# A change to a kernel

A Trainium2 kernel in Tile. Each change is traced through the code before it is run; then its result is given, and at the end why.

## The inputs

From the reference program:

~~~python
D_MODEL = 2048
BATCH = 1
SEQ = 256
DEPTH = 2
GRID_W = 64
CTX_LEN = 256
EPS = 1e-6
ROPE_BASE = 10000.0
D_A = 512
N_BLK_A = 8
BLK_A = D_A // N_BLK_A
CONV_A = 4
LRU_C = 8.0
N_HEADS_B = 4
HEAD_DIM_B = 128
D_B = N_HEADS_B * HEAD_DIM_B
CONV_B = 4
CHUNK_B = 64
N_Q_HEADS_C = 8
N_KV_HEADS_C = 2
HEAD_DIM_C = 128
D_Q_C = N_Q_HEADS_C * HEAD_DIM_C
D_KV_C = N_KV_HEADS_C * HEAD_DIM_C
Q_BLOCK = 128
D_MIX = D_A + D_B + D_Q_C
IN_SIZES = (D_A, D_A, 3 * D_B, D_B, 2 * N_HEADS_B, 2 * N_HEADS_B, D_Q_C, D_KV_C, D_KV_C, D_Q_C)
D_IN = sum(IN_SIZES)
kernel_name = 'hybrid_rglru_gdn_gqa_prefix_trunk'
_drawn_inputs = setup_inputs
def setup_inputs(seed: int = 0) -> dict:
    key = jax.random.key(seed)
    ks = jax.random.split(key, 24)
    f32 = jnp.float32
    L, D = DEPTH, D_MODEL
    def nrm(k, shape, s):
        return jax.random.normal(k, shape, f32) * s
    def gain(k, shape):
        return 1.0 + 0.02 * jax.random.normal(k, shape, f32)
    u = jax.random.uniform(ks[14], (L, 2, D_A), f32, 0.9, 0.999)
    s = u ** (1.0 / LRU_C)
    lam_a = jnp.log(s) - jnp.log1p(-s)
    a_log_b = jnp.log(jax.random.uniform(ks[16], (L, 2, N_HEADS_B), f32, 1.0, 16.0))
    dt = jnp.exp(jax.random.uniform(ks[17], (L, 2, N_HEADS_B), f32, math.log(1e-3), math.log(1e-1)))
    dt_bias_b = dt + jnp.log(-jnp.expm1(-dt))
    return {
        'x': nrm(ks[0], (BATCH, SEQ, D), 1.0),
        'c': nrm(ks[1], (BATCH, D), 1.0),
        'ctx': nrm(ks[2], (BATCH, CTX_LEN, D), 1.0),
        'c_ctx': nrm(ks[3], (D,), 1.0),
        'norm_g': gain(ks[4], (L, D)),
        'w_mod': nrm(ks[5], (L, D, 3 * D), 0.5 * D ** -0.5),
        'b_mod': nrm(ks[6], (L, 3 * D), 0.02),
        'w_in': nrm(ks[7], (L, D, D_IN), D ** -0.5),
        'conv_a_w': nrm(ks[8], (L, CONV_A, D_A), CONV_A ** -0.5),
        'conv_a_b': nrm(ks[9], (L, D_A), 0.02),
        'w_ra': nrm(ks[10], (L, 2, N_BLK_A, BLK_A, BLK_A), BLK_A ** -0.5),
        'b_ra': nrm(ks[11], (L, 2, D_A), 0.02),
        'w_ia': nrm(ks[12], (L, 2, N_BLK_A, BLK_A, BLK_A), BLK_A ** -0.5),
        'b_ia': nrm(ks[13], (L, 2, D_A), 0.02),
        'lam_a': lam_a,
        'conv_b_w': nrm(ks[15], (L, CONV_B, 3 * D_B), CONV_B ** -0.5),
        'a_log_b': a_log_b,
        'dt_bias_b': dt_bias_b,
        'onorm_b': gain(ks[18], (L, HEAD_DIM_B)),
        'qn_c': gain(ks[19], (L, HEAD_DIM_C)),
        'kn_c': gain(ks[20], (L, HEAD_DIM_C)),
        'w_out': nrm(ks[21], (L, D_MIX, D), D_MIX ** -0.5),
        'final_g': gain(ks[22], (D,)),
    }
def setup_inputs(seed=0):
    import zlib
    import numpy as np
    out = dict(_drawn_inputs(seed))
    spreads = {}
    factors = {'norm_g': 6.244,
     'b_ra': 8.0,
     'b_ia': 8.0,
     'onorm_b': 8.0,
     'qn_c': 8.0,
     'kn_c': 8.0,
     'final_g': 2.835}
    for name, (base, spread) in spreads.items():
        noise = np.random.default_rng([zlib.crc32(name.encode()), seed]).standard_normal(out[name].shape)
        drawn = base * np.exp(spread * noise) if base else spread * noise
        out[name] = __import__('jax').numpy.asarray(drawn.astype(out[name].dtype))
    for name, factor in factors.items():
        out[name] = (out[name] * factor).astype(out[name].dtype)
    return out
~~~

## The kernel

This version passes the check below. Parts that the changes do not touch are left out, as marked.

~~~python
# ... lines 1 to 4 stand in the diff
from concourse._compat import with_exitstack
F32 = mybir.dt.float32
F32R = mybir.dt.float32r
BF16 = mybir.dt.bfloat16
AF = mybir.ActivationFunctionType
ALU = mybir.AluOpType
P = 128
KT = 16
T = 256
# ... lines 14 to 22 left out
TILES = [[(t[:2], int(t[2])) for t in (FIRST + " " + o).split()] for o in ORDER]
NSTART = 7
# ... lines 25 to 29 left out
START = dict(xa=0, ga=512, gq=1024, gk=1536, gv=2048, gb=2560, qc=3088, kc=4112, vc=4368, gc=4624)
BA0 = 3072
C_ID, C_ONE, C_TRI, C_END = 0, 128, 256, 512
M_MB, M_ID, M_N1, M_LV, M_END = 0, 256, 288, 352, 480
# ... lines 34 to 39 stand in the diff
    def __init__(self, engine, name):
        self.engine, self.name = engine, name
    def __getattr__(self, op):
        f = getattr(self.engine, op)
        def call(*args, **kw):
            out = kw["out"] if "out" in kw else args[0]
            n = 1
            for d in out.shape[1:]:
                n *= d
            if self.name == "pe":
                if op == "transpose":
                    cost = 0.109 * max(out.shape[1], 64) / P
                elif kw["lhsT"].dtype == F32R:
                    cost = max(n / 2400, 0.1 if out.shape[0] > 64 else 0.06)
                else:
                    cost = max(n / 600, 0.21 if out.shape[0] > 64 else 0.04)
                    if kw.get("tile_position", (0, 0)) != (0, 0) or out.shape[0] < 32:
                        cost = max(cost / 3.5, 0.04)
            elif self.name == "dve":
                cost = 0.06 + n / (1920 if op in ("tensor_scalar", "tensor_copy") else 960)
            elif self.name == "act":
                cost = 0.1 + n / 1200
            else:
                cost = 0.1 + n / 450
            c = self.clock
            c[self.name] = max(c[self.name], c["pe"]) + cost
            if self.name == "pe":
                Timed.last = ("pe", max(c["pe"], Timed.last[1]))
            else:
                Timed.last = (self.name, max(c[self.name], Timed.last[1] + cost + (HOP if Timed.last[0] != self.name else 0.0)))
            return f(*args, **kw)
        return call
# ... lines 72 to 86 stand in the diff
    def tmp(tag, shape=(P, TT), bufs=None, dt=F32):
        return wk.tile(list(shape), dt, tag=tag, name=tag, bufs=bufs or BUFS.get(tag, 2))
    def pt_():
        return psum("pt", bufs=1)
    def pa_():
        return psum("pa", bufs=2)
# ... lines 93 to 101 stand in the diff
    msk = big.tile([P, M_END], BF16, name="msk")
    maskb = [msk[:, M_MB + P * d:M_MB + P * d + P] for d in range(2)]
    idc = msk[:, M_ID:M_ID + 32]
    neg1 = msk[:, M_N1:M_N1 + 64].rearrange("p (d j) -> p d j", d=2)
    lvl = [msk[:, M_LV + 32 * n:M_LV + 32 * n + 32] for n in range(len(LEVELS))]
    fgt = big.tile([P, KT], F32, name="fgt")
# ... lines 108 to 114 stand in the diff
    pool.memset(zp, 0.0)
    mhalf = big.tile([P, 32], F32, name="mhalf")
    pool.memset(mhalf, -0.5)
# ... lines 118 to 126 left out
    act.activation(out=ctt, in_=ct, func=AF.Tanh, scale=0.5)
    dve.scalar_tensor_tensor(out=ctt, in0=ctt, scalar=1.0, in1=ct, op0=ALU.add, op1=ALU.mult)
    dve.tensor_scalar(out=cs, in0=ctt, scalar1=0.5, scalar2=None, op0=ALU.mult)
    sm = []
# ... lines 131 to 142 stand in the diff
    def rsqrt_small(out_, in_, n, add, mul):
        dve.tensor_scalar(out=out_, in0=in_, scalar1=add, scalar2=mul, op0=ALU.add, op1=ALU.mult)
        pool.tensor_tensor(out=out_, in0=out_, in1=mhalf[:, 0:n], op=ALU.pow)
    def square_into(sums, src, n, w, adder=pool):
        if n in (0, KT - 1):
            sums.append(tmp("o" if n == 0 else "kv"))
            for cc in [slice(0, w)] if n == 0 or w < TT else [slice(c, c + w // 2) for c in (0, w // 2)]:
                act.activation(out=sums[-1][:, cc], in_=src[:, cc], func=AF.Square)
        else:
            sq = tmp("t")
            act.activation(out=sq[:, 0:w], in_=src, func=AF.Square)
            adder.tensor_tensor(out=sums[0][:, 0:w], in0=sums[0][:, 0:w], in1=sq[:, 0:w], op=ALU.add)
    def rms_bcast(sums, w, between=lambda: None):
        n = w // P
        p1 = pt_()
        for c in range(n):
            for i, a in enumerate(sums):
# ... lines 160 to 167 left out
    def bias_mod(dst, src, bias, c, b):
        dve.tensor_tensor(out=dst, in0=src, in1=bias.unsqueeze(3).to_broadcast([P, c, b, 2]), op=ALU.add)
    def scale_gain(l, k0, n):
        dve.scalar_tensor_tensor(
            out=modA[l][:, k0:k0 + n, :], in0=modA[l][:, k0:k0 + n, :], scalar=1.0,
            in1=sm[l][:, S_G + k0:S_G + k0 + n].unsqueeze(2).to_broadcast([P, n, 2]), op0=ALU.add, op1=ALU.mult)
    def mod_narrow():
        pm = psum("pm", bufs=1)
        dve.memset(pm, 0.0)
        for u in range(KT):
            o = T * (u % 2)
# ... lines 179 to 190 stand in the diff
                              start=(j == 0), stop=(j == 7), tile_position=(0, 32 * c))
                if j < 7:
                    yield None
            mt = tmp("s", (P, P))
            act.copy(out=mt, in_=pm[:, o:o + P])
            yield None
            pe.transpose(out=pm[:, o + P:o + 2 * P], in_=mt, identity=ident)
            even = tmp("s", (P, P))
            dve.tensor_copy(even[:, 0:64], pm[:, o + P:o + P + 64])
            for g, dst in enumerate((modS[0], modA[0])):
                dve.scalar_tensor_tensor(out=dst[:, u, :], in0=pm[:, o + P + 64 + 32 * g:o + P + 66 + 32 * g], scalar=sm[0][:, S_BM + 16 * g + u:S_BM + 16 * g + u + 1],
# ... lines 202 to 204 left out
    mod_state = dict(raw=[])
    mods = [(gl, g, q, k) for gl, g in ((0, 2), (1, 0), (1, 1), (1, 2)) for q in range(4) for k in range(0, KT, 2)]
    def mod_load():
# ... lines 208 to 214 stand in the diff
            return
        mod_load()
        if mod_state["raw"]:
            mod_chunk(*mod_state["raw"].pop(0), engine or dve)
            mod_load()
    def mod_finish(upto):
        while any(m[:2] in upto for m in mods + mod_state["raw"]):
# ... lines 222 to 224 left out
    def mod_product(lhsT, w, stop):
        pm, o = mod_state["pm"], P * mod_state["q"]
        for c in range(4):
            pe.matmul(out=pm[32 * c:32 * c + 2, o:o + P], lhsT=lhsT, rhs=w[:, P * c:P * c + P],
                      start=mod_state["start"], stop=stop, tile_position=(0, 32 * c))
        mod_state["start"] = False
    def mod_chunk(l, g, q, k, wm, engine):
        if k + q == 0:
            mod_state["pm"] = psum("pm", bufs=1)
            dve.memset(mod_state["pm"], 0.0)
# ... lines 235 to 237 left out
        end = k + 2 == KT
        for i in range(2):
            acc = mod_state["acc"]
            if engine is pe:
                mod_product(cs[:, k + i, :], wm[:, i], end and i == 1 and acc is None)
            elif acc is None:
# ... lines 244 to 251 left out
    def mod_end(l, g, q, acc, ms):
# ... lines 253 to 261 left out
        pt = pt_()
        for b in range(4):
            pe.transpose(out=pt[:, b * P:b * P + P], in_=mt[:, b * P:b * P + P], identity=ident)
        dst = (modS, modA, modG)[g][l]
        bm = sm[l][:, S_BM + 16 * g:S_BM + 16 * g + 16].rearrange("p (c b) -> p c b", b=4)
        src = pt.rearrange("p (b c x) -> p c b x", b=4, c=4)
# ... lines 268 to 274 left out
    def split_x(k, src, cols=slice(0, TT)):
# ... lines 276 to 279 left out
    def modulate(l, k, rb):
        xr = tmp("u")
# ... lines 282 to 284 left out
        for m, cc in enumerate(half):
            dve.scalar_tensor_tensor(out=xr[:, cc], in0=Y[k][:, cc], scalar=modA[l][:, k, m:m + 1], in1=rb[:, cc], op0=ALU.mult, op1=ALU.mult)
        for m, cc in enumerate(half):
            act.activation(out=xh[k][:, cc], in_=xr[:, cc], func=AF.Identity, bias=modS[l][:, k, m:m + 1])
        for m, cc in enumerate(half):
            dve.scalar_tensor_tensor(out=xl[k][:, cc], in0=xr[:, cc], scalar=modS[l][:, k, m:m + 1], in1=xh[k][:, cc].bitcast(F32), op0=ALU.add, op1=ALU.subtract)
    def split_w(raw, n):
        wh = wp.tile([P, 512], F32R, tag="wh", name="wh")
        wl = wp.tile([P, 512], F32R, tag="wl", name="wl")
        act.copy(out=wh[:, 0:n], in_=raw)
        dve.tensor_tensor(out=wl[:, 0:n], in0=raw, in1=wh[:, 0:n].bitcast(F32), op=ALU.subtract)
        return wh, wl
    def split(a, hi=None, lo=None):
        n = a.shape[1]
        hi = tmp("wb", dt=F32R)[:, 0:n] if hi is None else hi
        lo = tmp("wb", dt=F32R)[:, 0:n] if lo is None else lo
        act.copy(out=hi, in_=a)
        dve.tensor_tensor(out=lo, in0=a, in1=hi.bitcast(F32), op=ALU.subtract)
        return hi, lo
    def product3(out, a, b):
        for i, (x, y) in enumerate(((0, 0), (1, 0), (0, 1))):
            pe.matmul(out=out, lhsT=a[x], rhs=b[y], start=(i == 0), stop=(i == 2))
    class Weights:
        def __init__(self, groups):
            self.todo = [(src, q) for g in groups for q in range(4) for src in g]
            self.raw = {}
            self.ready = []
        def ahead(self, n):
            while self.todo and len(self.ready) < n:
# ... lines 314 to 320 stand in the diff
        def take(self):
            self.ahead(1)
            return self.ready.pop(0)
# ... lines 324 to 328 left out
    def project(weights, ns, between):
        pz = [psum("pz") for _ in ns]
        for q in range(4):
            for i, n in enumerate(ns):
                wh, wl = weights.take()
                weights.ahead(3)
# ... lines 335 to 339 left out
    def softplus(dst, x, n):
        a = tmp("spa", (P, 32), bufs=1)[:, 0:n]
        e = tmp("spe", (P, 32), bufs=1)[:, 0:n]
        z = tmp("spz", (P, 32), bufs=1)[:, 0:n]
        dve.scalar_tensor_tensor(out=a, in0=x, scalar=-1.0, in1=x, op0=ALU.mult, op1=ALU.min)
        act.activation(out=e, in_=a, func=AF.Exp)
# ... lines 346 to 354 left out
    def conv(pz, wc, halves, bias=None, tag="u"):
# ... lines 356 to 375 left out
    def transposes(src, n, pt=None, w=P):
        pt = pt or pt_()
# ... lines 378 to 380 left out
    def c3(a, n=4):
        return a[:, 0:n * P].rearrange("p (c t) -> p c t", t=P)
    class Background:
        def __init__(self):
            self.lanes = ([], [], [])
            self.ready = [0.0, 0.0, 0.0]
        def add(self, lane, makes, g):
            if not self.lanes[lane]:
                self.ready[lane] = max(self.ready[lane], clock["pe"], Timed.last[1]) + LATENCY
            self.lanes[lane].append((makes, g))
        def begin(self, makes, g):
            Timed.last = ("", clock["pe"])
            next(g)
            self.add(2, makes, g)
            Timed.last = ("", 0.0)
        def step(self, lane):
            q = self.lanes[lane]
            if q:
                clock["pe"] = max(clock["pe"], self.ready[lane])
                Timed.last = ("", clock["pe"])
                try:
                    next(q[0][1])
                except StopIteration:
                    q.pop(0)
                self.ready[lane] = max(clock["pe"], Timed.last[1]) + LATENCY
                Timed.last = ("", 0.0)
        def pump(self):
            for lane in (2, 0, 1):
                if self.lanes[lane] and self.ready[lane] <= clock["pe"] and max(clock["dve"], clock["act"]) <= clock["pe"] + BACKLOG:
                    self.step(lane)
        def need(self, *ks):
            for lane in (2, 0, 1):
                q = self.lanes[lane]
                while any(m in ks for m, _ in q):
                    self.step(lane)
        def drain(self):
            while any(self.lanes):
                for lane in (2, 0, 1):
                    self.step(lane)
    bg = Background()
# ... lines 421 to 431 stand in the diff
        dve.tensor_tensor(out=bs[:, :, 16:32], in0=bv, in1=bs[:, :, 0:16].bitcast(F32), op=ALU.subtract)
        return bs
    def start_layer(l, acc, bs, wide):
        first = [psum("pz"), psum("pz"), pa_(), pa_(), pb_(), pb_()]
        narrow = mod_narrow() if l == 0 else iter(())
        pr = rms_bcast(acc, TT, lambda: [mod_step(pe) if l else next(narrow, None) for _ in range(FILL if l else 8)])
        rb = tmp("wa")
        def advance(n):
            for _ in range(n):
                u = next(narrow, None)
                if u is not None:
# ... lines 443 to 451 left out
        first.append(pt_())
        for k in range(KT):
# ... lines 454 to 459 left out
            for i in sorted(range(NSTART), key=lambda i: wide(TILES[l][i][0])):
# ... lines 461 to 463 left out
            first_w.pop(k)
        return first
    def layer(l, acc, bs):
        last = l == 1
        s = sm[l]
        nq = T if last else TT
        ncq = nq // P
# ... lines 471 to 477 stand in the diff
        dve.tensor_scalar(out=nl, in0=s[:, S_LAM:S_LAM + 8], scalar1=-1.0, scalar2=None, op0=ALU.mult)
        softplus(sp, nl, 8)
        m4sp = big.tile([P, 8], F32, tag="m4sp", name="m4sp")
        m2sp = big.tile([P, 8], F32, tag="m2sp", name="m2sp")
        dve.tensor_scalar(out=m4sp, in0=sp, scalar1=-4.0, scalar2=None, op0=ALU.mult)
        dve.tensor_scalar(out=m2sp, in0=sp, scalar1=-2.0, scalar2=None, op0=ALU.mult)
# ... lines 484 to 488 left out
        act.activation(out=nea, in_=s[:, S_AL:S_AL + 8], func=AF.Exp)
# ... lines 490 to 493 left out
        def yt(k):
            if ydst[k] is None:
# ... lines 496 to 498 left out
        gate = {}
        gated, ready = set(), set()
        def branch_result(k, src, cc, scale=None):
            ready.add(k)
            y = yt(k)[:, cc]
            if k in gated:
                dve.scalar_tensor_tensor(out=y, in0=src, scalar=0.5 if scale is None else scale, in1=y, op0=ALU.mult, op1=ALU.mult)
            elif scale is None:
                act.copy(out=y, in_=src)
            else:
                act.activation(out=y, in_=src, func=AF.Copy, scale=scale)
        def beta_alpha():
# ... lines 511 to 514 left out
            raw = tmp("wa")
            act.copy(out=raw[0:32, :], in_=pba[0:32, :])
            yield
            pb = transposes(lambda t: raw[0:32, t * P:t * P + P], 4, pt_(), 32)
# ... lines 519 to 523 left out
            act.activation(out=beta, in_=ba[:, :, 0:8], func=AF.Tanh, scale=0.5)
            dve.tensor_scalar(out=beta, in0=beta, scalar1=0.5, scalar2=0.5, op0=ALU.mult, op1=ALU.add)
            al = tmp("al", (P, 4, 8), bufs=1)
            dve.tensor_tensor(out=al, in0=ba[:, :, 8:16], in1=s[:, S_DT:S_DT + 8].unsqueeze(1).to_broadcast([P, 4, 8]), op=ALU.add)
            spl = tmp("spl", (P, 4, 8), bufs=1)
# ... lines 529 to 541 left out
            act.activation(out=pos, in_=cum, func=AF.Exp)
# ... lines 543 to 546 left out
            tail = big.tile([P, 4, 8], F32, tag="tail", name="tail")
            dve.tensor_tensor(out=tail, in0=cv[:, 2], in1=cum, op=ALU.subtract)
            act.activation(out=tail, in_=tail, func=AF.Exp)
            etot = big.tile([P, 4, 8], F32, tag="etot", name="etot")
            act.activation(out=etot, in_=cv[:, 2], func=AF.Exp)
            yield
            pr = pt_()
            pe.transpose(out=pr[0:32, 0:P], in_=cum.rearrange("p t c -> p (t c)"), identity=ident)
# ... lines 555 to 561 stand in the diff
        gd = {}
        def gdn_k(h, pz):
            u = conv(pz, s[:, S_CB + 4 * (4 + h):S_CB + 4 * (4 + h) + 4], (0, 1))
            kq = tmp("kq", (P, 4, 2, P))
            silu2(kq[:, :, 0, :], u, TT)
            gd[h] = dict(kq=kq)
            yield
            pt = transposes(lambda c: kq[:, c, 0, :], 4)
            ss = tmp("ss", (P, 8))
            sumsq(ss, pt, 4)
            kt = tmp("kv")
            act.copy(out=kt, in_=pt)
# ... lines 574 to 576 left out
            pool.tensor_tensor(out=r2[:, 4:8], in0=ss[:, 0:4], in1=phalf[:, 0:4], op=ALU.pow)
            dve.tensor_scalar(out=r2[:, 4:8], in0=r2[:, 4:8], scalar1=0.5, scalar2=None, op0=ALU.mult)
            gd[h].update(kt=kt, r2=r2)
        def gdn_v(h, pz):
# ... lines 581 to 583 left out
            pt = transposes(lambda c: u[:, c * P:c * P + P], 4)
            vt = tmp("kv")
            dve.tensor_tensor(out=c3(vt), in0=c3(pt), in1=gd[h]["r2"][:, 4:8].unsqueeze(2).to_broadcast([P, 4, P]), op=ALU.mult)
            gd[h]["vt"] = vt
        def gdn_q(h, pz):
# ... lines 589 to 592 left out
            pt = transposes(lambda c: kq[:, c, 1, :], ncq)
            rq = tmp("rq", (P, 8))
            sumsq(rq, pt, ncq)
            rsqrt_small(rq[:, 0:ncq], rq[:, 0:ncq], ncq, 4 * EPS, 128.0)
            bg.add(0, 4 + h, gdn_head(h, rq))
        def gdn_head(h, rq):
            kq, kt, vt = gd[h]["kq"], gd[h]["kt"], gd[h]["vt"]
            bb = tmp("bb", (P, 2, 4, 2))
            for x, name in enumerate(("beta", "bt")):
                dve.tensor_tensor(out=bb[:, x], in0=gate[name].rearrange("p c (d h) -> p c d h", d=2)[:, :, :, h],
                                  in1=gd[h]["r2"][:, 0:4].unsqueeze(2).to_broadcast([P, 4, 2]), op=ALU.mult)
            kk = [pa_() for _ in range(2)]
# ... lines 605 to 607 left out
                          rhs=kq[:, c].rearrange("p x t -> p (x t)")[:, 0:w], start=True, stop=True)
            kkv = [k_.rearrange("p (c x t) -> p c x t", c=2, x=2) for k_ in kk]
            qkds, dts = [], []
# ... lines 611 to 617 stand in the diff
                dts.append(dt_)
                yield
            a2 = tmp("wa")
# ... lines 621 to 624 left out
            for x in range(2):
                dve.tensor_tensor(out=c3(a2[:, 256 * x:], 2), in0=c3(a2[:, 256 * x:], 2), in1=kkv[x][:, :, 0, :], op=ALU.mult)
            yield
            for d in range(2):
                qkd = dts[d]
                for x in range(2):
                    if 2 * x < ncq:
                        dve.tensor_tensor(out=c3(qkd[:, 256 * x:], 2), in0=kkv[x][:, :, 1, :], in1=c3(dts[d][:, 256 * x:], 2), op=ALU.mult)
                qkds.append(qkd)
            yield
            tts = yield from invert(a2)
            order = [(2, 3, 0, 1), (3, 2, 1, 0)]
            st = [None, None]
            o = tmp("o")
            seen = set()
            for step in range(4):
                cs_ = [order[d][step] for d in range(2)]
                ccs = [slice(c * P, c * P + P) for c in cs_]
                pbs = [pa_() for _ in range(2)]
# ... lines 644 to 697 left out
            pt = transposes(lambda c: o[:, c * P:c * P + P], ncq, pa_())
            branch_result(4 + h, pt[:, 0:nq], slice(0, nq), (hon if 4 + h in gated else s[:, S_ON:S_ON + 1]))
        def invert(a2):
            rows = [slice(32 * i, 32 * i + 32) for i in range(4)]
# ... lines 702 to 721 left out
            def small(lhsT, rhs, across):
# ... lines 723 to 742 left out
            px = small(lambda r, c, u: ym[rows[r], c, :], lambda r, c: tt[rows[r], 1 - r % 2, c, :], 1)
            for i in range(4):
                copy = act.copy if i % 2 else dve.tensor_copy
                copy(fv[rows[i], :, :, rows[i]], tt[rows[i]])
                copy(fv[rows[i], i % 2, :, rows[i ^ 1]], px[rows[i]])
            yield
            half = [slice(64 * i, 64 * i + 64) for i in range(2)]
            def large(lhsT, rhs, across):
                p = pa_()
                for c in range(4):
                    for r in range(2):
                        u = r ^ across
                        pe.matmul(out=p[half[u], 64 * c:64 * c + 64], lhsT=lhsT(r, c, u), rhs=rhs(r, c), start=True, stop=True, tile_position=(64 * r, 64 * u))
                return p[:, 0:T].rearrange("p (c t) -> p c t", c=4)
            pt = large(lambda r, c, u: fv[half[r], r, c, half[r]], lambda r, c: ident[half[r], half[r]], 0)
            t2 = tmp("c", (P, 4, 64))
            act.copy(out=t2, in_=pt)
# ... lines 760 to 766 left out
                (act.copy if u else dve.tensor_copy)(fv[half[u], u, :, half[1 - u]], px[half[u]])
            yield
            return [full[:, d, :] for d in range(2)]
# ... lines 770 to 776 stand in the diff
            th = tmp("th", (P, 2, TT), bufs=1)
            ab = []
            for d in range(2):
                j = 4 * d + t
                rg = tmp("wb", dt=F32R)
                rg = split(rgt[:, T * d:T * d + T], rg[:, 0:T], rg[:, T:TT])
                yield
                a, gu = tmp("wb"), tmp("wb")
                for g, dst in ((0, a), (1, gu)):
                    pg = pb_()
                    product3(pg, [x[:, P * g:P * g + P] for x in rg], us)
                    act.activation(out=dst, in_=pg, func=AF.Tanh, scale=0.5, bias=hb[:, 8 * g + j:8 * g + j + 1])
                    yield
                dve.scalar_tensor_tensor(out=gu, in0=gu, scalar=1.0, in1=u, op0=ALU.add, op1=ALU.mult)
                act.activation(out=th[:, d], in_=a, func=AF.Tanh, scale=m2sp[:, j:j + 1], bias=m2sp[:, j:j + 1])
                act.activation(out=a, in_=a, func=AF.Exp, scale=m4sp[:, j:j + 1], bias=m4sp[:, j:j + 1])
                dve.scalar_tensor_tensor(out=a, in0=a, scalar=1.0, in1=th[:, d], op0=ALU.add, op1=ALU.mult)
                dve.tensor_scalar(out=a, in0=a, scalar1=1.0, scalar2=None, op0=ALU.add)
                ab.append((a, gu))
                yield
            act.activation(out=th, in_=th, func=AF.Sqrt, scale=-1.0, bias=tiny)
            yield
            for d, (a, b) in enumerate(ab):
# ... lines 800 to 814 left out
            else:
                dve.tensor_tensor(out=yt(t), in0=th[:, 0, 0:nq], in1=th[:, 1, 0:nq], op=ALU.add)
                ready.add(t)
        at = {}
        def rope(dst, src, ctab, stab):
            t1 = tmp("t")
            dve.tensor_tensor(out=t1[0:64, 0:T], in0=src[64:128, 0:T], in1=stab[64:128, :], op=ALU.mult)
            dve.tensor_tensor(out=t1[64:128, 0:T], in0=src[0:64, 0:T], in1=stab[0:64, :], op=ALU.mult)
            dve.tensor_tensor(out=dst[:, 0:T], in0=src[:, 0:T], in1=ctab, op=ALU.mult)
            dve.tensor_tensor(out=dst[:, 0:T], in0=dst[:, 0:T], in1=t1[:, 0:T], op=ALU.add)
        def attn_k(g, pz):
# ... lines 826 to 828 left out
            pt = transposes(lambda c: u[:, c * P:c * P + P], 4)
            ss = tmp("ss", (P, 8))
            sumsq(ss, pt, 4)
            rsqrt_small(ss[:, 0:4], ss[:, 0:4], 4, 128.0 * EPS, 1.0 / 128.0)
            kt = tmp("wb")
            dve.tensor_tensor(out=c3(kt), in0=c3(pt), in1=ss[:, 0:4].unsqueeze(2).to_broadcast([P, 4, P]), op=ALU.mult)
            yield
            p2 = transposes(lambda c: kt[:, c * P:c * P + P], 4)
            kk = tmp("wb")
# ... lines 838 to 844 stand in the diff
            at["k"] = split(kk)
        def attn_v(g, pz):
            u = tmp("u")
            act.copy(out=u, in_=pz)
            yield
            pt = transposes(lambda c: u[:, c * P:c * P + P], 4)
            vt = tmp("wb")
            act.copy(out=vt, in_=pt)
            at["v"] = vt
        def attn_q(h, pz):
# ... lines 855 to 857 left out
            pt = transposes(lambda c: u[:, c * P:c * P + P], ncq)
            rq = tmp("rqa", (P, 8), bufs=3)
            sumsq(rq, pt, ncq)
# ... lines 861 to 865 left out
            bg.add(1, 8 + h, attend(h, at["k"], at["v"], q, rq))
        def attend(h, kk, vt, q, rq):
            qs = split(q[:, 0:nq])
            yield
            for c in range(ncq):
# ... lines 871 to 883 left out
                pt = transposes(lambda x: pr[:, x * P:x * P + P], nkt, pb_())
# ... lines 885 to 933 left out
        tiles = TILES[l][NSTART:]
        groups = [[t] for t in tiles]
        weights = Weights([[w_in[l, n]] for n in range(len(tiles))] + [[w_out[l, n]] for n in range(KT)])
        weights.ahead(3)
        bg.add(2, "ba", beta_alpha())
        for t, pz in reversed(list(zip(TILES[l][:NSTART], first))):
            if t[0] in ("ga", "gb", "gc"):
                consume(*t, pz)
        for t, pz in zip(TILES[l][:NSTART], first):
            if t[0] not in ("ga", "gb", "gc"):
                consume(*t, pz)
        for n, g in enumerate(groups):
            hold[0] = n >= len(groups) - HOLD
            pzs = project(weights, [TT if wide(kind) else T for kind, _ in g], between)
            for (kind, i), pz in zip(g, pzs):
                consume(kind, i, pz)
# ... lines 950 to 955 left out
        for n in range(KT):
            pz, = project(weights, [nq], between)
            if not last and n == KT - 4:
                gw.append(gate_weights(l + 1))
            if not last and n == KT - 1:
                first_weights(l + 1, 0)
            if last:
                y = Y[n][:, 0:T]
                dve.scalar_tensor_tensor(out=y, in0=pz[:, 0:T], scalar=modG[l][:, n, 0:1], in1=y, op0=ALU.mult, op1=ALU.add)
                square_into(acc, y, n, T)
# ... lines 966 to 972 stand in the diff
                    dve.scalar_tensor_tensor(out=Y[n][:, cc], in0=pz[:, cc], scalar=modG[l][:, n, m:m + 1], in1=xr[:, cc], op0=ALU.mult, op1=ALU.add)
                square_into(acc, Y[n], n, TT)
        return acc
# ... lines 976 to 984 left out
    for k in range(KT):
        o = Y[k][:, T:TT]
        if k == 2:
# ... lines 988 to 994 stand in the diff
    i = np.arange(P)
    c[:, C_ID:C_ID + P] = np.eye(P)
    c[:, C_ONE:C_ONE + P] = 1.0
    for d in range(2):
        ok = (i[:, None] <= i[None, :]) if d == 0 else (i[:, None] >= i[None, :])
        c[:, C_TRI + P * d:C_TRI + P * d + P] = ok
# ... lines 1001 to 1005 left out
    for n, b in enumerate(LEVELS):
        m_[:, M_LV + 32 * n:M_LV + 32 * n + 32] = np.where((r // (2 * b) == q // (2 * b)) & (r // b != q // b), -1.0, 0.0)
    tok = np.arange(T)
    inv = (10000.0 ** (-np.arange(32, dtype=np.float32) / 32)).astype(np.float32)
# ... lines 1010 to 1013 left out
def kernel(**inputs):
    import numpy as np
    import concourse.bacc as bacc
    from concourse.bass_utils import run_bass_kernel_spmd as run
    a = {k: np.asarray(v) for k, v in inputs.items()}
    L = 2
    def feat(v):
        return np.swapaxes(v.reshape(v.shape[:-1] + (-1, P)), -1, -2)
    xT = np.concatenate([a["x"][0].T.reshape(KT, P, T), a["ctx"][0].T.reshape(KT, P, T)], 2).transpose(1, 0, 2)
    cT = np.stack([feat(a["c"][0]), feat(a["c_ctx"])], 2)
    w_mod = a["w_mod"]
    w_mod0 = w_mod[0, :, :4096].reshape(8, 2, P, 2, KT, P).transpose(4, 0, 2, 1, 3, 5).reshape(KT, 8, P, 512)
# ... lines 1026 to 1031 left out
    w_first = np.concatenate([w_in[..., c:c + P] for c in cols[0][:NSTART]], -1)
    w_ba = w_in[..., BA0:BA0 + 16].transpose(0, 2, 1, 3).reshape(L, P, 256)
    w_out_t = a["w_out"].reshape(L, 2, 8, P, KT, P).transpose(0, 4, 1, 3, 2, 5).reshape(L, KT, 2, P, 1024)
    w_rg = np.zeros((L, 4, P, 2, 2, P), np.float32)
# ... lines 1036 to 1040 left out
    small = np.concatenate([
# ... lines 1042 to 1048 left out
    consts, masks, rope = _constants(np)
# ... lines 1050 to 1053 left out
    args = [nc.dram_tensor(k, v.shape, mybir.dt.from_np(v.dtype), kind="ExternalInput").ap() for k, v in arrays.items()]
    args.append(nc.dram_tensor("out_0", (P, KT, T), F32, kind="ExternalOutput").ap())
# ... lines 1056 to 1060 left out
~~~

## The check

Each version is built for the chip and then run in the instruction-level simulator with its race detector on. The run must end, and the outputs must be finite and agree with the reference within bounds. A version can fail by a data race, a semaphore race, a deadlock, NaN or inf, wrong values, a read of memory that it has not written, or a refusal by the build. The simulator fills memory that was never written with NaN and refuses most reads of bytes that still belong to an earlier tile. Tile gives a tile its slot at its first write; tiles of one tag take their slots in the order in which the code first writes them, while other ready work may be reordered; a deadlock over slots is found when the kernel is built.

## Change 1, to the kernel above

~~~diff
--- before.py
+++ after.py
@@ -1,4 +1,6 @@
-from contextlib import ExitStack
+import heapq
+import math
+from contextlib import ExitStack, contextmanager
 import concourse.bass as bass
 import concourse.tile as tile
 from concourse import mybir
@@ -34,6 +36,210 @@
 S_G, S_BM, S_CA, S_CAB, S_CB, S_BR, S_BI, S_LAM = 0, 16, 64, 80, 84, 132, 140, 148
 S_AL, S_DT, S_ON, S_QN, S_KN = 156, 164, 172, 173, 174
 S_END = 175
+class Plan:
+    def __init__(self, tc):
+        self.tc = tc
+        self.ops, self.access, self.rings = [], {}, {}
+        self.dep = []
+        self.whole = set()
+        self.born_of, self.first_use = {}, {}
+        self.current = None
+        self.bias = 0
+    def born(self, t, tag, bufs):
+        ring = self.rings.setdefault(tag, [])
+        old = set()
+        if len(ring) >= bufs:
+            old = {i for i, _, _ in self.access.get(ring.pop(0), ())}
+        name = t.tensor.name if hasattr(t, "tensor") else t.name
+        ring.append(name)
+        self.born_of[name] = tag
+        self.access[name] = [(i, None, True) for i in old]
+        return t
+    @contextmanager
+    def run(self):
+        outer, self.current = self.current, self.current if self.current is not None else len(self.ops)
+        yield
+        self.current = outer
+    @contextmanager
+    def ahead(self, n):
+        self.bias += n
+        yield
+        self.bias -= n
+    @staticmethod
+    def region(a):
+        step = a.ap[0][0] or 1
+        p, f = divmod(a.offset, step)
+        lo = f + sum(min(0, (n - 1) * s) for s, n in a.ap[1:])
+        hi = f + sum(max(0, (n - 1) * s) for s, n in a.ap[1:]) + 1
+        return p, p + a.ap[0][1], lo, hi
+    def enter(self, engine, inst, outs, ins, cost, tail, kind="", size=0):
+        i = len(self.ops)
+        deps = set()
+        for a, write in [(a, False) for a in ins] + [(a, True) for a in outs]:
+            name = a.tensor.name
+            if name.startswith("in_"):
+                continue
+            bank = name.split("_")[0] in ("pz", "pa", "pb", "pt", "pm")
+            r = (0, P, 0, 1 << 30) if bank or name in self.whole else self.region(a)
+            kept = []
+            for j, q, w in self.access.get(name, ()):
+                hit = q is None or (q[0] < r[1] and r[0] < q[1] and q[2] < r[3] and r[2] < q[3])
+                if hit and (write or w) and j != i:
+                    deps.add(j)
+                covered = write and q is not None and r[0] <= q[0] and q[1] <= r[1] and r[2] <= q[2] and q[3] <= r[3]
+                if not covered or j == i:
+                    kept.append((j, q, w))
+            kept.append((i, r, write))
+            self.access[name] = kept
+        for a in outs:
+            tag = self.born_of.pop(a.tensor.name, None)
+            if tag is not None:
+                before = self.first_use.get(tag)
+                if before is not None and before != i:
+                    deps.add(before)
+                    if self.ops[before][0] != engine:
+                        self.chain(inst, self.ops[before][1])
+                self.first_use[tag] = i
+        self.ops.append((engine, inst, cost, tail, kind, size, self.current, i - self.bias))
+        self.dep.append(deps)
+    def order(self):
+        ops, dep, n = self.ops, self.dep, len(self.ops)
+        unit = [o[6] if o[6] is not None else i for i, o in enumerate(ops)]
+        members = {}
+        for i in range(n):
+            members.setdefault(unit[i], []).append(i)
+        udep = {u: {unit[j] for i in m for j in dep[i]} - {u} for u, m in members.items()}
+        after = {u: [] for u in members}
+        for u, d in udep.items():
+            for v in d:
+                after[v].append(u)
+        left = {u: len(d) for u, d in udep.items()}
+        done, free = [0.0] * n, {}
+        mode, table, dma = "", "tanh", 0.0
+        waiting, ready = {}, {}
+        lists = {}
+        def enlist(u):
+            e = ops[u][0]
+            at = 0.0
+            for i in members[u]:
+                for j in dep[i]:
+                    if unit[j] != u:
+                        at = max(at, done[j] if ops[j][0] != e else done[j] - ops[j][3])
+            heapq.heappush(waiting.setdefault(e, []), (at, ops[u][7], u))
+        for u in members:
+            if not left[u]:
+                enlist(u)
+        self.waits = 0.0
+        total = len(members)
+        while total:
+            best = None
+            for e in set(waiting) | set(ready):
+                w, r = waiting.setdefault(e, []), ready.setdefault(e, [])
+                t = free.get(e, 0.0)
+                if not r:
+                    if not w:
+                        continue
+                    t = max(t, w[0][0])
+                if best is None or t < best[0]:
+                    best = (t, e)
+            t, e = best
+            w, r = waiting[e], ready[e]
+            while w and w[0][0] <= t:
+                _, p, u = heapq.heappop(w)
+                heapq.heappush(r, (p, u))
+            _, u = heapq.heappop(r)
+            total -= 1
+            for i in members[u]:
+                _, inst, cost, tail, kind, size, _, _ = ops[i]
+                start = max(t, max((done[j] for j in dep[i] if unit[j] == u and ops[j][0] != e), default=0.0))
+                if e == "pe":
+                    if kind == "s" and mode != "s":
+                        cost += 0.095
+                    elif kind != "s" and mode == "s":
+                        cost += 0.21 if kind == "r" else 0.11
+                    elif kind == "r" and mode == "f":
+                        cost += 0.02
+                    mode = kind
+                elif e == "act" and kind and kind != table:
+                    table = kind
+                    cost += 1.28
+                t = start + cost
+                done[i] = t + tail + 0.04
+                if size:
+                    dma = max(dma, t + 1.5) + size / 335e3
+                    done[i] = dma + 0.9
+                lists.setdefault(e, []).append(inst)
+            free[e] = t
+            for v in after[u]:
+                left[v] -= 1
+                if not left[v]:
+                    enlist(v)
+        self.end = max(free.values())
+        for insts in lists.values():
+            for a, b in zip(insts, insts[1:]):
+                self.chain(b, a)
+    def chain(self, inst, before):
+        self.tc.add_manual_dep(inst, before.name, mybir.DependencyInfo(mybir.DependencyClass.NoSync, mybir.DependencyReason.SCHED_ONLY), reason="order")
+class Planned:
+    def __init__(self, engine, name, plan):
+        self.engine, self.name, self.plan = engine, name, plan
+    def __getattr__(self, op):
+        f = getattr(self.engine, op)
+        def call(*args, **kw):
+            names = ("out", "data") if op == "memset" else ("out", "in_")
+            named = dict(zip(names, args), **kw)
+            outs = [named[k] for k in ("out", "accum_out") if named.get(k) is not None]
+            ins = [v for k, v in named.items() if k not in ("out", "accum_out") and hasattr(v, "tensor")]
+            as_ap = lambda a: a if hasattr(a, "ap") else a[:]
+            outs, ins = [as_ap(a) for a in outs], [as_ap(a) for a in ins]
+            out = outs[0]
+            n = 1
+            for _, d in out.ap[1:]:
+                n *= d
+            ins_n = lambda a: math.prod(d for _, d in a.ap[1:])
+            bank = any(str(getattr(a, "space", "")).upper().find(bass.MemoryType.PSUM) >= 0 or a.tensor.name.split("_")[0] in ("pz", "pa", "pb", "pt", "pm") for a in ins)
+            column = any(ins_n(a) == 1 for a in ins[1:]) and n > 1
+            kind, size, tail = "", 0, 0.0
+            if op == "dma_start":
+                cost, size = 0.06, 4 * n * out.ap[0][1]
+            elif self.name == "pe":
+                tail = 0.165
+                small = "tile_position" in named or out.ap[0][1] <= 64 and op != "transpose" and named["lhsT"].dtype != F32R
+                if op == "transpose":
+                    kind, cost = "f", max(0.109, n / 2400)
+                elif named["lhsT"].dtype == F32R:
+                    kind, cost = "s" if small else "r", max(n / 2195, 0.109) / (2 if small else 1)
+                elif small:
+                    kind, cost = "s", 0.017 if n <= 32 else 0.044 if n <= 64 else 0.054
+                else:
+                    kind, cost = "f", 2 * max(n / 1200 + 0.003, 0.109)
+            elif self.name == "dve":
+                tail = 0.085
+                if op == "reduce_max":
+                    n = ins_n(ins[0])
+                fast = op in ("tensor_scalar", "tensor_copy") and not bank
+                cost = max(0.068 + n / (480 if op == "tensor_tensor_scan" else 1920 if fast else 960) + 0.06 * column, 0.06)
+            elif self.name == "act":
+                tail = 0.095
+                func = str(kw.get("func", ""))
+                kind = "sqrt" if "Sqrt" in func else "tanh" if "Tanh" in func or "Exp" in func else ""
+                cost = (0.065 if bank else 0.095) + n / 1200 + 0.1 * column + 0.195 * ("accum_out" in kw)
+            else:
+                cost = 1.0 if kw.get("op") == ALU.pow else 0.3 + n / 540
+            inst = f(*args, **kw)
+            self.plan.enter(self.name, inst.ins, outs, ins, cost, tail, kind, size)
+            return inst
+        return call
+class PlannedPool:
+    def __init__(self, pool, plan, bufs):
+        self.pool, self.plan, self.bufs = pool, plan, bufs
+    def tile(self, shape, dt, name, tag=None, bufs=None):
+        kw = dict(name=name)
+        if tag is not None:
+            kw["tag"] = tag
+        if bufs is not None:
+            kw["bufs"] = bufs
+        return self.plan.born(self.pool.tile(shape, dt, **kw), (id(self), tag or name), bufs or self.bufs)
 class Timed:
     clock = dict(pe=0.0, dve=0.0, act=0.0, pool=0.0)
     last = ("", 0.0)
@@ -72,15 +278,17 @@
 @with_exitstack
 def trunk(ctx, tc, xT, cT, consts, masks, rope_t, small, fg, w_mod0, w_mod, w_first, w_in, w_ba, w_rg, w_out, out):
     nc = tc.nc
-    pe, dve, act, pool = Timed(nc.tensor, "pe"), Timed(nc.vector, "dve"), Timed(nc.scalar, "act"), Timed(nc.gpsimd, "pool")
+    plan = Plan(tc)
+    pe, dve, act, pool = (Timed(Planned(e, n, plan), n) for e, n in ((nc.tensor, "pe"), (nc.vector, "dve"), (nc.scalar, "act"), (nc.gpsimd, "pool")))
+    sync, act_queue = Planned(nc.sync, "sp", plan), Planned(nc.scalar, "act", plan)
     clock = Timed.clock
     for k in clock:
         clock[k] = 0.0
-    big = ctx.enter_context(tc.tile_pool(name="big", bufs=1))
-    wp = ctx.enter_context(tc.tile_pool(name="wp", bufs=4))
-    wk = ctx.enter_context(tc.tile_pool(name="wk", bufs=2))
-    ps = ctx.enter_context(tc.tile_pool(name="ps", bufs=2, space=bass.MemoryType.PSUM))
-    dram = ctx.enter_context(tc.tile_pool(name="dram", bufs=1, space=bass.MemoryType.DRAM))
+    big = PlannedPool(ctx.enter_context(tc.tile_pool(name="big", bufs=1)), plan, 1)
+    wp = PlannedPool(ctx.enter_context(tc.tile_pool(name="wp", bufs=4)), plan, 4)
+    wk = PlannedPool(ctx.enter_context(tc.tile_pool(name="wk", bufs=2)), plan, 2)
+    ps = PlannedPool(ctx.enter_context(tc.tile_pool(name="ps", bufs=2, space=bass.MemoryType.PSUM)), plan, 2)
+    dram = PlannedPool(ctx.enter_context(tc.tile_pool(name="dram", bufs=1, space=bass.MemoryType.DRAM)), plan, 1)
     def psum(tag, shape=(P, TT), bufs=2):
         return ps.tile(list(shape), F32, tag=tag, name=tag, bufs=bufs)
     BUFS = dict(u=2, t=2, wa=4, wb=8, kv=4, kq=2, o=1, c=2, s=6)
@@ -93,9 +301,9 @@
     def pb_():
         return psum("pb", bufs=2)
     ct = big.tile([P, KT, 2], F32, name="ct")
-    nc.sync.dma_start(out=ct, in_=cT)
+    sync.dma_start(out=ct, in_=cT)
     cst = big.tile([P, C_END], F32, name="cst")
-    nc.sync.dma_start(out=cst[:, 0:C_TRI], in_=consts[:, 0:C_TRI])
+    sync.dma_start(out=cst[:, 0:C_TRI], in_=consts[:, 0:C_TRI])
     ident = cst[:, C_ID:C_ID + P]
     ones = cst[:, C_ONE:C_ONE + P]
     tri = [cst[:, C_TRI + P * d:C_TRI + P * d + P] for d in range(2)]
@@ -108,7 +316,7 @@
     Y = []
     for k in range(KT):
         y = big.tile([P, TT], F32, tag=f"Y{k}", name=f"Y{k}")
-        nc.sync.dma_start(out=y, in_=xT[:, k, :])
+        sync.dma_start(out=y, in_=xT[:, k, :])
         Y.append(y)
     cs = big.tile([P, KT, 2], F32, name="cs")
     zp = big.tile([P, 2, 260], F32, name="zp")
@@ -131,12 +339,12 @@
     for l in range(2):
         s = big.tile([P, S_END], F32, name=f"small{l}")
         sm.append(s)
-    nc.sync.dma_start(out=sm[0], in_=small[0])
+    sync.dma_start(out=sm[0], in_=small[0])
     def late_loads():
-        nc.sync.dma_start(out=msk, in_=masks)
-        nc.sync.dma_start(out=cst[:, C_TRI:C_END], in_=consts[:, C_TRI:C_END])
-        nc.sync.dma_start(out=sm[1], in_=small[1])
-        nc.sync.dma_start(out=fgt, in_=fg)
+        sync.dma_start(out=msk, in_=masks)
+        sync.dma_start(out=cst[:, C_TRI:C_END], in_=consts[:, C_TRI:C_END])
+        sync.dma_start(out=sm[1], in_=small[1])
+        sync.dma_start(out=fgt, in_=fg)
     modS = [big.tile([P, KT, 2], F32, name=f"modS{l}") for l in range(2)]
     modG = [big.tile([P, KT, 2], F32, name=f"modG{l}") for l in range(2)]
     modA = [big.tile([P, KT, 2], F32, name=f"modA{l}") for l in range(2)]
@@ -179,12 +387,12 @@
             for j in range(8):
                 if j < 4:
                     wm = tmp("wa" if j == 2 else "wb")
-                    nc.sync.dma_start(out=wm, in_=w_mod0[u, j])
+                    sync.dma_start(out=wm, in_=w_mod0[u, j])
                 else:
                     if j % 2 == 0:
                         tag = "kq" if j == 6 else ("full", "th")[u % 2]
                         two = tmp(tag, (P, 2, TT), bufs=BUFS.get(tag, 1))
-                        nc.sync.dma_start(out=two, in_=w_mod0[u, j:j + 2].rearrange("j p c -> p j c"))
+                        sync.dma_start(out=two, in_=w_mod0[u, j:j + 2].rearrange("j p c -> p j c"))
                     wm = two[:, j % 2]
                 for c in range(4):
                     pe.matmul(out=pm[32 * c:32 * c + 2, o:o + P], lhsT=cs[:, 2 * j + c // 2, :], rhs=wm[:, c * P:c * P + P],
@@ -208,7 +416,7 @@
         if mods and len(mod_state["raw"]) < 2:
             l, g, q, k = mods.pop(0)
             wm = wp.tile([P, 2, TT], F32, tag="wraw", name="wm", bufs=4)
-            nc.sync.dma_start(out=wm, in_=w_mod[l, g, q, k // 2].rearrange("p (s c) -> p s c", s=2))
+            sync.dma_start(out=wm, in_=w_mod[l, g, q, k // 2].rearrange("p (s c) -> p s c", s=2))
             mod_state["raw"].append((l, g, q, k, wm))
     def mod_step(engine=None):
         if any(m == "mod" for m, _ in bg.lanes[2]):
@@ -314,7 +522,7 @@
                 src, q = self.todo.pop(0)
                 if q % 2 == 0:
                     raw = wp.tile([P, 1024], F32, tag="wraw", name="wraw", bufs=4)
-                    nc.sync.dma_start(out=raw, in_=src[q // 2])
+                    sync.dma_start(out=raw, in_=src[q // 2])
                     self.raw[id(src)] = raw
                 raw = self.raw[id(src)]
                 self.ready.append(split_w(raw[:, 512 * (q % 2):512 * (q % 2) + 512], 512))
@@ -421,11 +629,11 @@
     first_w = {}
     def first_weights(l, k):
         raw = wp.tile([P, 1024], F32, tag="wraw", name="wraw", bufs=4)
-        nc.sync.dma_start(out=raw[:, 0:P * NSTART], in_=w_first[l, k])
+        sync.dma_start(out=raw[:, 0:P * NSTART], in_=w_first[l, k])
         first_w[k] = [split_w(raw[:, 0:512], 512), split_w(raw[:, 512:P * NSTART], P * NSTART - 512)]
     def gate_weights(l):
         bw = tmp("kv")
-        nc.sync.dma_start(out=bw[:, 0:T], in_=w_ba[l])
+        sync.dma_start(out=bw[:, 0:T], in_=w_ba[l])
         bs = tmp("kv", (P, KT, 32), dt=F32R)
         bv = bw[:, 0:T].rearrange("p (k c) -> p k c", c=16)
         act.copy(out=bs[:, :, 0:16], in_=bv)
@@ -471,7 +679,7 @@
         cq = big.tile([P, T], F32, tag="cq", name="cq")
         sq_ = big.tile([P, T], F32, tag="sq", name="sq")
         for dst, o in ((cq, 0), (sq_, T)):
-            nc.sync.dma_start(out=dst, in_=rope_t[:, o:o + T])
+            sync.dma_start(out=dst, in_=rope_t[:, o:o + T])
             dve.tensor_scalar(out=dst, in0=dst, scalar1=s[:, S_QN:S_QN + 1], scalar2=None, op0=ALU.mult)
         sp = big.tile([P, 8], F32, tag="sp", name="sp")
         nl = tmp("nl", (P, 8), bufs=1)
@@ -555,7 +763,8 @@
             rows = tmp("s", (P, P))[0:32, :]
             act.copy(out=rows, in_=pr[0:32, 0:P])
             rd = dram.tile([4, 8, P], F32, tag="rows", name="rows_d")
-            nc.sync.dma_start(out=rd.rearrange("t c i -> (t c) i"), in_=rows)
+            plan.whole.add(rd.tensor.name if hasattr(rd, "tensor") else rd.name)
+            sync.dma_start(out=rd.rearrange("t c i -> (t c) i"), in_=rows)
             bt = big.tile([P, 4, 8], F32, tag="bt", name="bt")
             dve.tensor_tensor(out=bt, in0=beta, in1=tail, op=ALU.mult)
             gate.update(rd=rd, bt=bt, beta=beta, graw=graw, ncum=ncum, neg=neg, pos=pos, tail=tail, etot=etot)
@@ -611,7 +820,7 @@
             for d in range(2):
                 j = 4 * d + h
                 dt_ = tmp("wa")
-                nc.sync.dma_start(out=c3(dt_), in_=gate["rd"][:, j, :].partition_broadcast(P))
+                sync.dma_start(out=c3(dt_), in_=gate["rd"][:, j, :].partition_broadcast(P))
                 pool.tensor_tensor(out=c3(dt_), in0=c3(dt_), in1=maskb[d].unsqueeze(1).to_broadcast([P, 4, P]), op=ALU.add)
                 for c in range(4):
                     act.activation(out=dt_[:, c * P:c * P + P], in_=dt_[:, c * P:c * P + P], func=AF.Exp, bias=gate["ncum"][:, c, j:j + 1])
@@ -770,7 +979,7 @@
         def rglru(t, pz):
             u = conv(pz, s[:, S_CA + 4 * t:S_CA + 4 * t + 4], (0, 1), bias=s[:, S_CAB + t:S_CAB + t + 1], tag="wb")
             rgt = tmp("wa")
-            nc.sync.dma_start(out=rgt, in_=w_rg[l, t].rearrange("p d g j -> p (d g j)"))
+            sync.dma_start(out=rgt, in_=w_rg[l, t].rearrange("p d g j -> p (d g j)"))
             bg.add(1, t, rglru_scan(t, u, rgt))
         def rglru_scan(t, u, rgt):
             us = split(u)
@@ -838,7 +1047,7 @@
             kr = tmp("u")
             act.copy(out=kr, in_=p2)
             cosin = tmp("t")
-            nc.sync.dma_start(out=cosin, in_=rope_t)
+            sync.dma_start(out=cosin, in_=rope_t)
             dve.tensor_scalar(out=cosin, in0=cosin, scalar1=s[:, S_KN:S_KN + 1], scalar2=None, op0=ALU.mult)
             rope(kk, kr, cosin[:, 0:T], cosin[:, T:TT])
             dve.tensor_scalar(out=kk[:, T:TT], in0=kr[:, T:TT], scalar1=s[:, S_KN:S_KN + 1], scalar2=None, op0=ALU.mult)
@@ -966,7 +1175,7 @@
                 act.activation(out=Y[n][:, T:TT], in_=y, func=AF.Copy, scale=fgt[:, n:n + 1])
             else:
                 xr = tmp("u")
-                nc.sync.dma_start(out=xr, in_=xT[:, n, :])
+                sync.dma_start(out=xr, in_=xT[:, n, :])
                 Y[n] = big.tile([P, TT], F32, tag=f"Y{n}", name=f"Y{n}")
                 for m in range(2):
                     cc = slice(T * m, T * m + T)
@@ -988,7 +1197,8 @@
             dve.tensor_copy(rb[:, 0:T], pr[:, 0:T])
         on_pool = k > 2 and k % 3 == 2
         (pool if on_pool else dve).tensor_tensor(out=o, in0=o, in1=(rb if k >= 2 else pr)[:, 0:T], op=ALU.mult)
-        (nc.sync if k % 2 else nc.scalar).dma_start(out=out[:, k, :], in_=o)
+        (sync if k % 2 else act_queue).dma_start(out=out[:, k, :], in_=o)
+    plan.order()
 def _constants(np):
     c = np.zeros((P, C_END), np.float32)
     m_ = np.zeros((P, M_END), np.float32)
~~~

### Trace

1. Hunks in order.
 - Imports: `heapq`, `math`, `contextmanager`.
 - `Plan`, `Planned` and `PlannedPool` are added. They record instructions, compute a list schedule, and add NoSync edges. They own no memory or semaphore.
 - `trunk`: engines become `Timed(Planned(...))`; `sync` and `act_queue` are made; five pools are wrapped with bufs 1, 4, 2, 2, 1.
 - About fifteen `nc.sync.dma_start` lines become `sync.dma_start`, with the same operands.
 - `rows_d` (DRAM, tag "rows") enters `plan.whole`.
 - The output DMA uses `sync`/`act_queue`, then `plan.order()` runs.

2. Are the emitted operations changed? `Planned.call` ends with `inst = f(*args, **kw)`, so every operand reaches the builder as before. `PlannedPool.tile` passes shape, dtype, `name`, `tag` and `bufs` unchanged. `psum` still asks for "pz" 2, "pa" 2, "pb" 2, "pt" 1, "pm" 1, which is 8 banks. No byte of SBUF is added. No operand, dtype or partition changes, so arithmetic and space stay the same. Only order per engine changes.

3. Is tracking handed all operands? `memset(zp, 0.0)` gives names `("out","data")`, and 0.0 has no `tensor`, so it drops out. `dve.tensor_copy(even[:, 0:64], pm[...])` maps to out and `in_`. Matmuls give `lhsT` and `rhs` by keyword; pointer scalars (`bias=`, `scale=`, `scalar1=`) are keywords with `tensor`. `accum_out` counts as an output. An unsliced tile used as input, such as `in_=mt`, is seen only if the tile carries `tensor`. The printed lines hedge this in `born` but do not show it. A lost input would weaken the plan only, since the builder's own dependency tracking still sees the operand.

4. Can the plan create a data race? `chain` only calls `add_manual_dep(... NoSync ...)`. Data edges come from Tile's own access history, which still sees each instruction. A same-engine read after write on the Vector engine needs a semaphore wait (the Trainium skill, VectorE page: the DRAIN does not make it safe). Those waits come from Tile's RAW edges, which the hunk does not remove. An extra order-only edge between the same pair adds an order; nothing printed shows it replacing the data edge.

5. Is the recorded graph acyclic? `enter` takes `i = len(self.ops)`, and every dependency comes from entries already recorded. `before` in `first_use` is also earlier. So every edge points backwards in code order. `run` and `ahead` are never called, so `current` stays None and each unit is a single instruction. In `order` a unit enters a heap only when `left[u]` is zero, so all units are popped and `total` reaches 0. Engine chains follow pop order, and a unit is popped only after all its recorded predecessors. The pop sequence is therefore a topological order for the recorded edges and the chains together.

6. Is a true dependency missing, so that a chain closes a cycle? `region` on a tile slice: partition step `ap[0][0]`, `divmod(offset, step)` gives start partition and column. For `pm[32*c:32*c+2, o:o+P]` the name begins with "pm", so the whole bank is used, and the matmuls into it order as writes. For `fv[rows[i], ...]` lo and hi span the strides, which is conservative. `unsqueeze().to_broadcast` has stride 0 and adds nothing. `bitcast(F32)` of F32R keeps the element size.

7. DRAM: `gate["rd"][:, j, :].partition_broadcast(P)` has partition step 0, where `step = ... or 1` would give a false region. The name is in `whole`, so write and read both take `(0, P, 0, 1<<30)` and the read depends on the write. That closes it. The completion wait itself is still Tile's.

8. Dropped entries: an older entry is discarded only when a write covers it. That write already depends on it, because `hit and (write or w)` holds. Order stays transitive.

9. Slots: `born` pops the oldest tile when the ring is full and snapshots its accesses at the `tile()` call, not at the first write. Could the popped tile be used after the snapshot? Take "wb", 8 bufs: `a, gu = tmp("wb"), tmp("wb")`; `gu` is written after a yield. Other lanes may allocate meanwhile. Their tile can be written first, while the ring is in call order. `first_use` orders first writes as the code emits them, and each new tile waits on a distinct popped tile, so live tiles stay within 8 as long as the popped ones are finished.

10. "th", bufs 1: born at the start of `rglru_scan`, written later. The scans sit in lane 1, and `step` runs only `q[0]` to its end, so the previous `th` is finished before the next birth. "o", bufs 1: `gdn_head` sits in lane 0, equally sequential; the sums tile "o" is spent in `rms_bcast` earlier. "pz": `project` births a tile before `between` runs; the popped one was consumed two projects earlier, and `begin` runs `next(g)`, which in `gdn_k` and `attn_v` reads `pz` at once.

11. "wraw", 4 bufs: weights and `mod_load` share it. A `wm` may be held with at most 2 in `mod_state["raw"]`. If four weight births pass before its chunk, the ring pops it early and the plan misses its late reads. `between` and lines 324 to 328 and 335 to 339 are left out, so the pace cannot be counted. Those DMAs all sit on the sync queue with code-order priority, and first writes are chained, so the plan drifts little from code order there. This is the residual risk, of form D.

12. First writes from different engines: the cross-engine `chain(inst, before)` holds Tile to the code's first-write order, which is the order its slots follow. The chain and the plan agree, as `deps.add(before)` also enters the schedule.

13. PSUM conflicts: the PSUM page says accesses by two engines to one bank and quadrant must be kept apart. Tile serialises same-bank accesses within a tensor; two reads of a bank stay its concern, as before. `act_queue` DMA goes in the "act" list, matching its real queue.

14. Weighing: values, space and operands are untouched, and the added edges form a topological order of the recorded graph. The riskiest new access is the early snapshot in `born` against a tile held in "wraw"; `first_use` and its `chain` are what bound it. Nothing printed follows to a cycle. The forecast is a pass, with a slot deadlock at build as the alternative.

Verdict before the run: it passes the check (chance of passing: 66 in 100).

### Result

The version deadlocked.

~~~text
DeadlockException: Deadlock detected!
Tile wa_1039 (needed by I-1040, InstDMACopy from kernel.py::229) is waiting for a slot of tag 'wa' (without tag= or offset=, a tile's tag is its name) of pool 'wk' (bufs=4); all of that tag's slots are held by wa_293, wa_763, wa_855, wa_947.
Tile wh_974 (needed by I-976, InstTensorCopy from kernel.py::229) is waiting for a slot of tag 'wh' (without tag= or offset=, a tile's tag is its name) of pool 'wp' (bufs=4); all of that tag's slots are held by wh_790, wh_878, wh_882, wh_970.
If the tiles on a line above must be live at the same time, raise bufs= for their tag or give some of them another tag.
  line 1266, in kernel: with tile.TileContext(nc) as tc:
~~~

## Trying a fix

First line: DMA I-1040 needs wa_1039, while wa_293, wa_763, wa_855 and wa_947 fill the four slots. wa_293 is likely `rb`, which `modulate` reads for every k; the others are likely one `j == 2` load per u. Three slots therefore rotate, so wa_1039 needs wa_763 freed. `ring.pop(0)` in `born` retires `rb` by age with its accesses so far, so the plan rotates four. It likely places I-1040 on sync before `wb` loads that wa_763's matmuls follow. The second line, wh_974, likely sits behind the stalled TensorE chain. A repair must choose slots by last use, once every access is recorded. Mending `born` rather than retagging `rb` also covers `at["k"]` and `at["v"]`, which outlive younger "wb" tiles. Every access must follow its tile's first write.

~~~diff
--- before.py
+++ after.py
@@ -47,13 +47,18 @@
         self.bias = 0
     def born(self, t, tag, bufs):
-        ring = self.rings.setdefault(tag, [])
-        old = set()
-        if len(ring) >= bufs:
-            old = {i for i, _, _ in self.access.get(ring.pop(0), ())}
+        self.rings.setdefault(tag, (bufs, []))
         name = t.tensor.name if hasattr(t, "tensor") else t.name
-        ring.append(name)
         self.born_of[name] = tag
-        self.access[name] = [(i, None, True) for i in old]
+        self.access[name] = []
         return t
+    def slots(self):
+        for bufs, tiles in self.rings.values():
+            held = []
+            for i, name in tiles:
+                if len(held) >= bufs:
+                    old = min(held, key=max)
+                    held.remove(old)
+                    self.dep[i] |= old - {i}
+                held.append({j for j, _, _ in self.access[name]})
     @contextmanager
     def run(self):
@@ -101,7 +106,10 @@
                         self.chain(inst, self.ops[before][1])
                 self.first_use[tag] = i
+                self.rings[tag][1].append((i, a.tensor.name))
+                self.access[a.tensor.name].append((i, None, True))
         self.ops.append((engine, inst, cost, tail, kind, size, self.current, i - self.bias))
         self.dep.append(deps)
     def order(self):
+        self.slots()
         ops, dep, n = self.ops, self.dep, len(self.ops)
         unit = [o[6] if o[6] is not None else i for i, o in enumerate(ops)]
~~~

Each tag's tiles now form at most `bufs` serial chains, and first writes stay in code order, so the earliest unfinished operation of the plan always finds a slot; `rb` keeps its slot until its last read. No space is added. Where background work interleaves, a slot may be awaited from an operation later in the code; such edges could close a cycle and stop `order`. A dependency that Tile draws more coarsely than `region` could also still deadlock. A pass is somewhat likelier than not. Chance of passing: 62 in 100.

The patched version deadlocked.

~~~text
DeadlockException: Deadlock detected!
  line 1274, in kernel: with tile.TileContext(nc) as tc:
~~~

### A second try, on top of the first

The first fault no longer shows: the message names no tile and no slot, only line 1274, where the TileContext is entered. Another fault, likely hidden before, now shows. `order` popped every unit, so its recorded graph has no cycle; the cycle likely needs an edge that Tile draws and `enter` omits. Tile serialises any two engines' accesses to one bank of a tensor, reads included, in code order. `enter` widens a bank to its whole range but tests `write or w`, so two reads stay unordered. The copies out of `px` alternate ScalarE and VectorE: if the plan puts a later read first, and that engine-chain leads to the earlier read, the chain and Tile's edge close a cycle. Step 13 left these reads to Tile. The record must order every pair on a bank.

~~~diff
--- before.py
+++ after.py
@@ -90,5 +90,5 @@
             for j, q, w in self.access.get(name, ()):
                 hit = q is None or (q[0] < r[1] and r[0] < q[1] and q[2] < r[3] and r[2] < q[3])
-                if hit and (write or w) and j != i:
+                if hit and (write or w or bank) and j != i:
                     deps.add(j)
                 covered = write and q is not None and r[0] <= q[0] and q[1] <= r[1] and r[2] <= q[2] and q[3] <= r[3]
~~~

With `bank` in the test, every access to a PSUM tile depends on the earlier ones, so the plan and its chains can no longer reverse two reads that Tile keeps in code order. The added edges all point backwards in code and take no space. Together with a slot edge pointing forwards they could still close a cycle inside `order`. Another dependency that Tile draws more coarsely, on SBUF or DRAM, could remain, since the message names no instruction; still, a pass is likelier. Chance of passing: 66 in 100.

The patched version passed the check.

The run bears out both repairs together, though not on a chip. The second edit was the only difference between a deadlock and a pass; no run tested the second without the first, nor, by itself, the entry that ties each access to the first write. The patch cures the fault. `or bank` also orders two reads by one engine. That wa_293 is `rb` rests on left-out lines, and that copies out of `px` were the reads that met is only inferred.

## Why change 1 failed

A tile's slot comes free only after its last use, by whichever instruction that comes. A plan that fixes engine order has to wait for that release as well as for data.

The second run deadlocked again, and the pass after one added condition bears out a second rule. Tile keeps two engines' accesses to one PSUM bank of a tensor in code order, reads included, so a plan must keep that order too.

Before the change, no chain fixed the engines' order. Tile's own scheduling followed both rules, and other ready work could go ahead of an instruction that waited.

On a chip. The build stops while the instructions are being ordered, so no program exists and nothing reaches a chip.

The trace in hindsight. Step 9 went wrong. It quoted the snapshot at the `tile()` call, asked the right question, then closed with "as long as the popped ones are finished", which was the point to prove. Step 11 named early popping and form D, but looked only at "wraw" and called the drift small.

The printed place to test was `start_layer`: `rb = tmp("wa")`, four slots, with `mod_narrow` taking a "wa" tile for each `u` while `modulate`, whose calls stand in lines left out, likely still has `rb` to read.

Step 10 treated "th" as belonging to the scans alone, though `("full", "th")[u % 2]` in `mod_narrow` uses it too. The messages do not name that tag.

Step 14 said that `first_use` and its `chain` bound the early snapshot; they order first writes and do not bound when a slot is released.

Step 3 said that a lost input would weaken the plan only. An edge that the plan lacks can also let a chain run against an order that Tile keeps, and then the build deadlocks. The count in step 1 is low as well, though it decides nothing: the diff changes twenty `nc.sync.dma_start` lines besides the output's.

Step 5 proved the order topological only for recorded edges and chains. Slot releases were not fully among them, nor were two engines' reads of one bank, which step 13 left to Tile "as before". The chains were new, so that was no longer safe. The patched version passes once those reads are recorded, though the second message names no instruction.

To carry over. When a change fixes engine order from its own model, check that the model frees a slot only after the old tile's last use, including uses issued after the new tile's `tile()` call, and that its order cannot run against any order Tile keeps, such as that of two engines' reads of one PSUM bank. An acyclic graph of the recorded edges and chains is not enough.
